# A change to a kernel

A Trainium2 kernel in Tile. Each change is traced through the code before it is run; then its result is given, and at the end why.

## The inputs

From the reference program:

~~~python
D_MODEL = 1024
BATCH = 1
SEQ = 1024
DEPTH = 1
PLE_DIM = 256
NORM_EPS = 1e-6
SSD_HEADS = 8
SSD_HEAD_DIM = 64
SSD_WIDTH = SSD_HEADS * SSD_HEAD_DIM
SSD_GROUPS = 2
SSD_STATE = 128
SSD_CONV = 4
SSD_CHUNK = 128
SSD_CONV_CH = SSD_WIDTH + 2 * SSD_GROUPS * SSD_STATE
DIFF_HEADS = 4
DIFF_QK_DIM = 32
DIFF_V_DIM = 2 * DIFF_QK_DIM
DIFF_QK_WIDTH = DIFF_HEADS * 2 * DIFF_QK_DIM
DIFF_WIDTH = DIFF_HEADS * DIFF_V_DIM
Q_BLOCK = 128
REL_BUCKETS = 32
REL_MAX_DIST = 128
MLSTM_HEADS = 4
MLSTM_HEAD_DIM = 64
MLSTM_WIDTH = MLSTM_HEADS * MLSTM_HEAD_DIM
MLSTM_CHUNK = 128
MIX_WIDTH = SSD_WIDTH + DIFF_WIDTH + MLSTM_WIDTH
FFN_HIDDEN = 256 * (-(-(8 * D_MODEL) // (3 * 256)))
IN_SPLITS = (SSD_WIDTH, SSD_CONV_CH, SSD_HEADS,
             DIFF_QK_WIDTH, DIFF_QK_WIDTH, DIFF_WIDTH,
             MLSTM_WIDTH, MLSTM_WIDTH, MLSTM_WIDTH, MLSTM_WIDTH, MLSTM_HEADS, MLSTM_HEADS)
IN_COLS = sum(IN_SPLITS)
kernel_name = "hybrid_ssd_diffattn_mlstm_trunk"
~~~

The reference program's inputs, by name, type and shape:

~~~text
x: float32 [1, 1024, 1024]
p: float32 [1, 1, 1024, 256]
norm1_w: float32 [1, 1024]
w_in: float32 [1, 1024, 3344]
ssd_conv_w: float32 [1, 4, 1024]
ssd_conv_b: float32 [1, 1024]
ssd_dt_bias: float32 [1, 8]
ssd_a_log: float32 [1, 8]
ssd_d: float32 [1, 8]
ssd_norm_w: float32 [1, 512]
diff_lq1: float32 [1, 32]
diff_lk1: float32 [1, 32]
diff_lq2: float32 [1, 32]
diff_lk2: float32 [1, 32]
diff_norm_w: float32 [1, 64]
rel_bias: float32 [32, 4]
mlstm_i_bias: float32 [1, 4]
mlstm_f_bias: float32 [1, 4]
mlstm_norm_w: float32 [1, 256]
w_out: float32 [1, 1024, 1024]
norm2_w: float32 [1, 1024]
w_ffn_gate: float32 [1, 1024, 2816]
w_ffn_up: float32 [1, 1024, 2816]
w_ffn_down: float32 [1, 2816, 1024]
ple_gate_w: float32 [1, 1024, 1024]
ple_proj_w: float32 [1, 256, 1024]
final_norm_w: float32 [1024]
~~~

## The kernel

This version passes the check below. Parts that the changes do not touch are left out, as marked.

~~~python
import math
from contextlib import ExitStack, contextmanager
import numpy as np
import concourse.bass as bass
import concourse.tile as tile
from concourse import mybir
from concourse.masks import make_identity
from concourse._compat import with_exitstack
F32 = mybir.dt.float32
F32R = mybir.dt.float32r
AF = mybir.ActivationFunctionType
ALU = mybir.AluOpType
AX = mybir.AxisListType
PSUM = bass.MemoryType.PSUM
DRAM = bass.MemoryType.DRAM
P = 128
S = 1024
D = 1024
NT = S // P
KT = D // P
H2 = 512
EPS = 1e-6
FF = 2816
NF = FF // P
C_Z, C_XBC, C_DT, C_DQ, C_DK, C_DV = 0, 512, 1536, 1544, 1800, 2056
C_MQ, C_MK, C_MV, C_MO, C_MI = 2312, 2568, 2824, 3080, 3336
SMALL = 99
def layout(i):
# ... lines 29 to 37 left out
    tiles = [w[:, c:c + P] for c in c0]
# ... lines 39 to 46 left out
    def col(v, n):
        return np.asarray(v).reshape(n, P).T
    def row(v):
        return np.broadcast_to(np.asarray(v).reshape(1, -1), (P, np.asarray(v).size))
    cwt = np.asarray(i["ssd_conv_w"])[0].reshape(4, 8, P).transpose(2, 1, 0).reshape(P, 32)
    dsk = np.asarray(i["ssd_d"])[0].reshape(4, 2).T
    o["small"] = np.concatenate([
        cwt, col(i["ssd_conv_b"], 8), col(i["ssd_norm_w"], 4), col(i["mlstm_norm_w"], 2),
        np.tile(np.asarray(i["diff_norm_w"])[0], 2)[:, None], np.repeat(dsk, 64, axis=0),
# ... lines 56 to 67 left out
class InOrder:
    def __init__(self, tc, pe):
        self.tc, self.pe, self.last = tc, pe, None
    def _behind(self, ins):
        if self.last is not None:
            self.tc.add_manual_dep(ins.ins, self.last.name, mybir.DependencyInfo(
                mybir.DependencyClass.NoSync, mybir.DependencyReason.DATA), reason="program order")
        self.last = ins.ins
        return ins
    def matmul(self, *args, **kw):
        return self._behind(self.pe.matmul(*args, **kw))
    def transpose(self, *args, **kw):
        return self._behind(self.pe.transpose(*args, **kw))
    def dma_start(self, *args, **kw):
        return self._behind(self.pe.dma_start(*args, **kw))
@with_exitstack
def trunk(ctx: ExitStack, tc: tile.TileContext, a, out):
# ... lines 85 to 87 left out
    const = ctx.enter_context(tc.tile_pool(name="const", bufs=1))
    raw = ctx.enter_context(tc.tile_pool(name="raw", bufs=1))
    stream = ctx.enter_context(tc.tile_pool(name="stream", bufs=2))
    gp = ctx.enter_context(tc.tile_pool(name="gp", bufs=4))
    ymp = ctx.enter_context(tc.tile_pool(name="ymp", bufs=2))
    dram = ctx.enter_context(tc.tile_pool(name="dram", bufs=1, space=DRAM))
    def right(name, bufs=1):
        return tc.alloc_tile_pool(name=name, bufs=bufs, side="right", reuse_waits="tile")
    def left(name, bufs=1):
        return tc.alloc_tile_pool(name=name, bufs=bufs, side="left", reuse_waits="tile")
    def psum(name, bufs):
        return tc.alloc_tile_pool(name=name, bufs=bufs, space=PSUM, reuse_waits="tile")
    ident = const.tile([P, P], F32, name="ident")
    make_identity(nc, ident)
    ones = const.tile([P, P], F32, name="ones")
    pool.memset(ones, 1.0)
    tri = const.tile([P, P], F32, name="tri")
    pool.affine_select(tri, ones, pattern=[[1, P]], compare_op=ALU.is_ge, fill=0.0, base=0, channel_multiplier=-1)
    mhalf = const.tile([P, 16], F32, name="mhalf")
    pool.memset(mhalf, -0.5)
    def split(src, hi, lo, eng):
        act.copy(hi, src)
        eng.tensor_tensor(lo, src, hi.bitcast(F32), ALU.subtract)
    def load_split(src, hi, lo, eng, pl=None, bufs=1):
        r_ = (pl or raw).tile([P] + list(hi.shape)[1:], F32, tag="raw", name="raw", bufs=bufs)
        sync.dma_start(r_, src)
        split(r_, hi, lo, eng)
    def mm3_steps(ps, pairs):
        n = len(pairs)
        for i, (lh, ll, rh, rl) in enumerate(pairs):
            pe.matmul(ps, lh, rh, start=(i == 0), stop=False)
            pe.matmul(ps, lh, rl, start=False, stop=False)
            pe.matmul(ps, ll, rh, start=False, stop=(i == n - 1))
            yield
    def mm3(ps, pairs):
        for _ in mm3_steps(ps, pairs):
            pass
    up = left("up", 4)
    def parts(half, name):
        return [[up.tile([P, 4, H2], F32R, tag="AB"[half], name=f"{name}{half}{i}{j}") for j in range(2)]
                for i in range(2)]
    uT = [parts(half, "uT") for half in range(2)]
    def uh(half, k):
        return uT[half][0][k // 4][:, k % 4, :]
    def ul(half, k):
        return uT[half][1][k // 4][:, k % 4, :]
# ... lines 134 to 136 left out
    dv = p1pre.tile([P, NT, 256], F32, name="dv")
    p0 = right("p0", 1)
    arena = ymp.tile([P, 4 * H2], F32, tag="ym", name="arena")
    used = [0]
    def carve(parts_, *shape):
        n = math.prod(shape)
        v = arena[0:parts_, used[0]:used[0] + n]
        used[0] += n
        return v if len(shape) == 1 else v.rearrange(
            "p (a b) -> p a b", b=shape[1]) if len(shape) == 2 else v.rearrange(
            "p (a b c) -> p a b c", b=shape[1], c=shape[2])
    gt = carve(P, NT, 16)
    ps0 = psum("ps0", 2)
    GW = 272
    wdvh = p0.tile([P, KT, GW], F32R, name="wdvh")
    wdvl = p0.tile([P, KT, GW], F32R, name="wdvl")
    sm = const.tile([P, SMALL], F32, name="sm")
    lq = p0.tile([P, P], F32, name="lq")
    buckets = p0.tile([32, 388], F32, name="buckets")
# ... lines 156 to 168 left out
    def rstd(ps, n, width, pl, eps=None):
        ms = pl.tile([P, width], F32, tag=f"ms{width}", name="ms", bufs=1)
        if eps is None:
            dve.tensor_scalar(ms, ps, 1.0 / n, EPS, ALU.mult, ALU.add)
        else:
            dve.scalar_tensor_tensor(ms, ps, 1.0 / n, eps, ALU.mult, ALU.add)
        rs = pl.tile([P, width], F32, tag=f"rs{width}", name="rs", bufs=1)
        pool.tensor_tensor(rs, ms, mhalf[:, :width], ALU.pow)
        return rs
    def token_rstd(sq, ps, n, pl):
        nt = sq.shape[-1] // P
        for t in range(nt):
            pe.matmul(ps[:, t:t + 1], sq[:, t * P:(t + 1) * P], ones[:, 0:1], start=True, stop=True)
        return rstd(ps[:, 0:nt], n, nt, pl)
    def spread(rs, pb):
        for t in range(rs.shape[-1]):
            pe.transpose(pb[:, t * P:(t + 1) * P], rs[:, t:t + 1].to_broadcast([P, P]), ident)
    @contextmanager
    def late(n):
        tc.cur_priority += n
        yield
        tc.cur_priority -= n
    def w_tile():
        return stream.tile([P, 2, KT, P], F32R, tag="st8", name="w")
    def split_w(src, w):
        for k in range(0, KT, 2):
            split(src[:, k:k + 2], w[:, 0, k:k + 2], w[:, 1, k:k + 2], pool)
    def load_w(src):
        w = w_tile()
        r_ = raw.tile([P, KT, P], F32, tag="raw", name="raw")
        sync.dma_start(r_, src)
        split_w(r_, w)
        return w
    KS = ((5, 6), (4, 5))
    XQ = 4
    xt = [[gp.tile([P, 4, H2], F32, tag="g8", name="xt") for _ in range(2)] for _ in range(2)]
    def x_tokens(t0, n):
        half, c = t0 // H2, slice(t0 % H2, t0 % H2 + n)
        return [xt[half][k // 4][:, k % 4, c] for k in range(KT)]
    def load_x(t0, n):
        half, m = t0 // H2, H2 // n
        for k in range(0, KT, m):
            sync.dma_start(xt[half][k // 4][:, k % 4:k % 4 + m, t0 % H2:t0 % H2 + n],
                           x[k * P:(k + m) * P, t0:t0 + n].rearrange("(i p) s -> p i s", p=P))
    def x_squares(t0, n):
        v = x_tokens(t0, n)
        ssq = p0.tile([P, n], F32, tag="ssq", name="ssq", bufs=2)
        act.activation(ssq, v[0], AF.Square)
        for k in range(1, KT):
            sq = p0.tile([P, n], F32, tag="sq", name="sq", bufs=4)
            act.activation(sq, v[k], AF.Square)
            dve.tensor_tensor(ssq, ssq, sq, ALU.add)
        return token_rstd(ssq, ps0.tile([P, 4], F32, tag="st", name="st", bufs=1), D, p0)
    def norm1(t0, n, rs):
        half, c = t0 // H2, slice(t0 % H2, t0 % H2 + n)
        pb = ps0.tile([P, n], F32, tag="rb", name="rb", bufs=1)
        spread(rs, pb)
        for k, v in enumerate(x_tokens(t0, n)):
            un = p0.tile([P, n], F32, tag="un", name="un", bufs=3)
            dve.scalar_tensor_tensor(un, v, n1w[:, k:k + 1], pb, ALU.mult, ALU.mult)
            split(un, uh(half, k)[:, c], ul(half, k)[:, c], dve)
    warm = p0.tile([P, 1], F32, name="warm")
    act.activation(warm, ones[:, 0:1], AF.Exp)
    load_x(0, 256)
    sync.dma_start(sm, a["small"][:, 0:SMALL])
    wqk = ymp.tile([P, 2, KT, P], F32, tag="ym", name="wqk")
    wdv = []
    for kk in range(0, KT, 2):
        if kk == XQ:
            load_x(256, 256)
        sync.dma_start(wqk[:, :, kk:kk + 2], a["w_tiles"][0:2, :, kk:kk + 2].rearrange("t p k c -> p t k c"))
        w_ = p0.tile([P, 2, GW], F32, tag="wdv", name="wdv", bufs=4)
        sync.dma_start(w_, a["w_dvg"][:, kk:kk + 2, :])
        wdv.append(w_)
    sync.dma_start(buckets, a["buckets"])
    sync.dma_start(lq, a["small"][:, SMALL:SMALL + P])
    load_x(H2, H2)
    skew = dram.tile([4, P * 384], F32, name="skew")
    rows = dram.tile([4, 384], F32, name="rows")
    def bias_rows():
        pb = pj.tile([4, 384], F32, tag="pj", name="pb")
        pe.matmul(pb, rb, oh, start=True, stop=True)
        bs = p0.tile([4, 384], F32, name="bs")
        act.copy(bs, pb)
        sync.dma_start(rows, bs)
        sync.dma_start(skew.rearrange("h (p u) -> p h u", u=384), rows[None].to_broadcast([P, 4, 384]))
    rs0 = x_squares(0, 256)
    wq, wk = w_tile(), w_tile()
    for k in range(0, KT, 2):
        if k == 2:
            norm1(0, 256, rs0)
        ks_ = slice(k, k + 2)
        split(wqk[:, 0, ks_], wq[:, 0, ks_], wq[:, 1, ks_], pool)
        split(wqk[:, 1, ks_], wk[:, 0, ks_], wk[:, 1, ks_], pool)
        split(wdv[k // 2], wdvh[:, ks_], wdvl[:, ks_], pool)
    q_d = [dram.tile([P, 4, S], F32, name=f"q_d{i}") for i in range(2)]
    k_d = [dram.tile([P, 4, S], F32, name=f"k_d{i}") for i in range(2)]
    def qk_evac(dst, parts_, scale):
        def evac(ps, half):
            c = slice(half * H2, (half + 1) * H2)
            t_ = gp.tile([P, 4, H2], F32, tag="g8", name="qk")
            act.activation(t_[:, 0, :], ps, AF.Copy, scale=scale)
            dve.tensor_copy(t_[:, 1, :].bitcast(F32R), t_[:, 0, :])
            dve.tensor_tensor(t_[:, 2, :], t_[:, 0, :], t_[:, 1, :], ALU.subtract)
            for r, part in enumerate(parts_):
                sync.dma_start(dst[r * 32:(r + 1) * 32, :, c].rearrange("d m s -> (d m) s"), t_[:, 1 + part, :])
        return evac
    def q_evac(hp):
        return qk_evac(q_d[hp], (0, 0, 1, 1), -(32.0 ** -0.5))
    def k_evac(hp):
        return qk_evac(k_d[hp], (0, 1, 0, 1), 1.0)
    def proj_pairs(w, half):
        return [(w[:, 0, k, :], w[:, 1, k, :], uh(half, k), ul(half, k)) for k in range(KT)]
    def dv_steps(half, t, name):
        c = slice(t * P, (t + 1) * P)
        ps = ps0.tile([P, GW], F32, tag="pd", name=name, bufs=4)
        return ps, mm3_steps(ps, [(uh(half, k)[:, c], ul(half, k)[:, c], wdvh[:, k, :], wdvl[:, k, :])
                                  for k in range(KT)])
    def dv_evac(half, t, ps):
        act.copy(dv[:, 4 * half + t, :], ps[:, 0:256])
        dve.tensor_copy(gt[:, 4 * half + t, :], ps[:, 256:272])
    pq, pk = (pj.tile([P, H2], F32, tag="pj", name=n) for n in ("pq", "pk"))
    pds = []
    for t0 in (0, 256):
        c = slice(t0, t0 + 256)
        steps = [mm3_steps(ps[:, c], [(w[:, 0, k, :], w[:, 1, k, :], uh(0, k)[:, c], ul(0, k)[:, c]) for k in range(KT)])
                 for ps, w in ((pq, wq), (pk, wk))]
# ... lines 296 to 311 left out
    pq, pk = (pj.tile([P, H2], F32, tag="pj", name=n) for n in ("pq", "pk"))
    for _ in zip(mm3_steps(pq, proj_pairs(wq, 1)), mm3_steps(pk, proj_pairs(wk, 1))):
# ... lines 314 to 317 left out
        ps, st = dv_steps(1, t, "pd")
        for _ in st:
# ... lines 320 to 326 left out
    SCB = 3
    psa = psum("psa", 2)
    def projections():
        n, w = 0, None
        while True:
# ... lines 332 to 334 left out
            else:
                w = w or load_w(a["w_tiles"][i])
                nxt = None
                for half in range(2):
                    ps = pj.tile([P, H2], F32, tag="pj", name="pj")
                    for k, _ in enumerate(mm3_steps(ps, proj_pairs(w, half))):
                        if half == 0 and k == 3:
                            nxt = next_w(n)
                        if k == 3 and rest[0]:
                            rest[0]()
                        yield 0.64
# ... lines 346 to 350 left out
    def next_w(n):
        for i, _ in jobs[n + 1:]:
            if i is not None:
                return load_w(a["w_tiles"][i])
        return None
# ... lines 356 to 358 left out
    def fill(us):
        owed[0] += us
        while owed[0] > 0 and done[0] < len(jobs):
            step()
    def step():
        if not running:
            running.append(projections())
        owed[0] -= next(running[0])
    def finish(n):
        while done[0] < n:
            step()
        owed[0] = 0.0
        if rest[0]:
            rest[0]()
            rest[0] = None
    G = (4.0, 2.5, 3.0, 3.0, 2.5)
    nacs = const.tile([P, NT, 8], F32, name="nacs")
    dtv = const.tile([P, NT, 8], F32, name="dtv")
    dst = const.tile([P, NT, 8], F32, name="dst")
    cdec = const.tile([P, NT, 8], F32, name="cdec")
    rg = const.tile([P, NT, 4], F32, name="rg")
    es = const.tile([P, NT, 4], F32, name="es")
    em = const.tile([P, NT, 4], F32, name="em")
    nlam = const.tile([P, 1], F32, name="nlam")
    acs_d = dram.tile([64, P], F32, name="acs_d")
    nmx_d = dram.tile([32, P], F32, name="nmx_d")
    wi_d = dram.tile([32, P], F32, name="wi_d")
# ... lines 386 to 408 left out
    pcs = psa.tile([P, 2, NT, 12], F32, tag="pt", bufs=6 - SCB, name="pcs")
# ... lines 410 to 422 left out
    ptr = psa.tile([P, 2, P], F32, tag="pt", bufs=6 - SCB, name="ptr")
# ... lines 424 to 426 left out
    dve.tensor_copy(acsr, ptr[0:64, 0, :])
    sync.dma_start(acs_d, acsr)
    rr = carve(32, P)
    dve.tensor_copy(rr, ptr[0:32, 1, :])
# ... lines 431 to 433 left out
    psm = psa.tile([P, 4, 64], F32, tag="pt", bufs=6 - SCB, name="psm")
# ... lines 435 to 448 left out
    dve.tensor_scalar(nmx, cmx, mpc, -1.0, ALU.max, ALU.mult)
    sync.dma_start(nmx_d, nmx)
    wir = carve(32, P)
    act.activation(wir, nmx, AF.Exp, bias=mpc)
    sync.dma_start(wi_d, wir)
    nml = carve(32, P)
    dve.tensor_copy(nml, nmx[:, 127:128].to_broadcast([32, P]))
# ... lines 456 to 470 left out
    LATE = 600
    AW = 5
    L1, L2, L3 = 200, 0, -100
    R, F = (34, 42), (2.5, 0.8, 8.0)
    SF, ME, MF = (1.9, 1.9), 0.6, (2.2, 2.2, 2.2)
    bcg, xg = [], []
    def conv_job(i, dst_, j, d):
        prev = [None]
        def evac(ps, half):
            st = p1.tile([P, 3 + H2], F32, tag="cst", name="cst", bufs=2)
            if half == 0:
                pool.memset(st[:, 0:3], 0.0)
            else:
                pool.tensor_copy(st[:, 0:3], prev[0][:, H2:H2 + 3])
            act.copy(st[:, 3:], ps)
            prev[0] = st
            if not dst_:
                dst_.extend(gp.tile([P, 4, H2], F32, tag="g8", name="conv") for _ in range(2))
            o = dst_[half][:, d, :]
            act.activation(o, ps, AF.Identity, scale=cw[:, j, 3:4], bias=cb[:, j:j + 1])
            with late(L1):
                for i in range(3):
                    dve.scalar_tensor_tensor(o, st[:, i:i + H2], cw[:, j, i:i + 1], o, ALU.mult, ALU.add)
        return i, evac
    ym = [ymp.tile([P, 4, H2], F32, tag="ym", name=f"ym{i}") for i in range(2)]
    last_exp = [None]
    asum = const.tile([P, 2, 16], F32, name="asum")
    def attention(hp):
        tb = p1.tile([P, 1280], F32, tag="tb", name="tb", bufs=2)
        pool.memset(tb[:, 256:1024], 0.0)
        for hl, o in ((0, 1024), (1, 0)):
            sync.dma_start(tb[:, o:o + 256], skew[2 * hp + hl, 127:127 + P * 383]
                           .rearrange("(p u) -> p u", u=383)[:, 0:256])
            pool.affine_select(tb[:, o + P:o + 256], tb[:, o + P:o + 256], pattern=[[-1, P]],
                               compare_op=ALU.is_ge, fill=1e30, base=0, channel_multiplier=1)
        ks = {}
        def load_keys(i):
            ks[i] = p1.tile([P, 4, H2], F32R, tag="ks", name="ks", bufs=2)
            pool.dma_start(ks[i], k_d[hp][:, :, i * H2:(i + 1) * H2])
        for qb in (range(NT - 1, -1, -1) if hp == 0 else range(NT)):
# ... lines 511 to 514 left out
            q_ = p1.tile([P, 4, P], F32R, tag="qs", name="qs", bufs=2)
            pool.dma_start(q_, q_d[hp][:, :, qb * P:(qb + 1) * P])
            def col(hl, b, qb=qb):
                return b if hl == 0 or qb == 0 else (b - (qb - 1)) % (qb + 1)
            def runs(hl):
                o = []
                for b in range(qb + 1):
                    if o and col(hl, b) == o[-1][2] + o[-1][1] and col(hl, b) % 4 and b % 4:
                        o[-1][1] += 1
                    else:
                        o.append([b, 1, col(hl, b)])
                return o
            yield pair(hp, qb, q_, dict(ks), tb, col, [runs(hl) for hl in range(2)])
    def pair(hp, qb, q_, ks, tb, col, runs):
# ... lines 529 to 533 left out
        pv = psa.tile([P, P], F32, tag="pt", bufs=6 - SCB, name="pv")
        for b1 in range(0, qb + 1, 4):
            groups = [range(b0, min(b0 + 2, qb + 1)) for b0 in range(b1, min(b1 + 4, qb + 1), 2)]
            ts = []
            for g in groups:
                tp = psa.tile([P, 2, 2, P], F32, tag="pt", bufs=6 - SCB, name="tp")
# ... lines 540 to 543 left out
                t_ = zp.tile([P, 2, 2, P], F32, tag="t2", name="aT", bufs=3)
                with late(L3):
                    act.copy(t_[:, 0:len(g)], tp[:, 0:len(g)])
                ts.append(t_)
            yield
            for g, t_ in zip(groups, ts):
                for b in g:
                    for hl in range(2):
                        h = 2 * hp + hl
                        pe.matmul(pv[hl * 64:(hl + 1) * 64, :], dv[:, b, h * 64:(h + 1) * 64], t_[:, b % 2, hl, :],
                                  start=(b == 0), stop=(b == qb))
        act.copy(ym[qb // 4][:, hp, (qb % 4) * P:(qb % 4 + 1) * P], pv)
    def scores(hp, qb, hl, q_, ks, tb, runs, e):
        kl = (qb + 1) * P
        nm = p1.tile([P, 4], F32, tag="nm", name="nm", bufs=6)
        rs0 = asum[:, qb // 4, 4 * (qb % 4) + 2 * hp + hl:4 * (qb % 4) + 2 * hp + hl + 1]
        rs = p1.tile([P, 1], F32, tag="rs", name="rs", bufs=6)
        t_ = tb[:, 1280 - kl:1280] if hl == 0 else tb[:, 0:kl] if qb else tb[:, P:2 * P]
        for m in range(2):
            hm = 2 * hl + m
            if qb >= 4:
                em_ = p1.tile([P, S], F32, tag=f"e{m}", name="e", bufs=4 - 3 * m)
            elif m == 0:
                em_ = p1.tile([P, S], F32, tag="e0", name="e", bufs=4)
# ... lines 568 to 570 left out
            for c0 in range(0, qb + 1, 4):
                ps = psa.tile([P, H2], F32, tag="sc", name="sc", bufs=SCB)
                for b, n, c in runs:
                    if c // 4 == c0 // 4:
                        pe.matmul(ps[:, (c - c0) * P:(c - c0 + n) * P], q_[:, hm, :],
                                  ks[b // 4][:, hm, (b % 4) * P:(b % 4 + n) * P], start=True, stop=True)
                cc = slice(c0 * P, min(kl, (c0 + 4) * P))
                acc = nm[:, m + c0 // 2:m + c0 // 2 + 1]
                dve.tensor_tensor_reduce(em_[:, cc], ps[:, 0:cc.stop - cc.start], t_[:, cc], 1.0, low,
                                         ALU.add, ALU.min, acc)
                low = acc
# ... lines 582 to 586 left out
        with late(L2):
            rr_ = p1.tile([P, 1], F32, tag="rr", name="rr", bufs=6)
# ... lines 589 to 592 left out
    def run_attention():
# ... lines 594 to 597 left out
        for u in range(-1, len(order)):
            new = next(pairs, None)
            us = rate[order[u][0]] * (order[u][1] + AW) if u >= 0 else F[0]
            for part in range(4):
                if part == 3 and now:
                    next(now)
                if new:
                    next(new)
                fill(us)
                if part == 3 and now:
                    next(now, None)
                for _ in part == 0 and old or ():
                    pass
            old, now = now, new
        for _ in old:
# ... lines 613 to 616 left out
    finish(len(jobs))
    with tc.issue_after(last_exp[0].ins):
        for i in range(2):
            act.activation(bcg[i], bcg[i], AF.Silu)
# ... lines 621 to 627 left out
    mq = [p2.tile([P, 2, H2], F32, name=f"mq{i}") for i in range(2)]
    mk = [p2.tile([P, 2, H2], F32, name=f"mk{i}") for i in range(2)]
    v1 = p2.tile([P, NT, 4, 65], F32, name="v1")
    pool.memset(v1[:, :, :, 64:65], 1.0)
    def mx(shape, name):
        return psx.tile([P] + shape, F32, tag="mx", name=name)
    p2a = right("p2a", 1)
    def copy_job(i, dst_, j, scale):
        def evac(ps, half):
            act.activation(dst_[half][:, j, :], ps, AF.Copy, scale=scale)
        return i, evac
    def v_job(i, j):
        def evac(ps, half):
            st = zp.tile([P, H2], F32, tag="t2", name="vst", bufs=3)
            act.copy(st, ps)
            def by_token():
                tp = mx([4, P], "vtp")
                for b in range(4):
                    pe.transpose(tp[:, b, :], st[:, b * P:(b + 1) * P], ident)
                dve.tensor_copy(v1[:, 4 * half:4 * half + 4, 2 * j:2 * j + 2, 0:64],
                                tp.rearrange("p b (h e) -> p b h e", h=2))
            return by_token
        return i, evac
    state = [None, None]
    cst = [p2.tile([P, 4, 65], F32, name=f"cst{i}") for i in range(2)]
    for i in range(2):
        pool.memset(cst[i], 0.0)
    def ssd_chunk(c, g):
        half, cc = c // 4, slice((c % 4) * P, (c % 4 + 1) * P)
        hs = slice(4 * g, 4 * g + 4)
        xT = xg[half][:, 2 * g:2 * g + 2, cc]
        bT = bcg[half][:, g, cc]
        cT = bcg[half][:, 2 + g, cc]
        ar = p2a.tile([P, 4, P], F32, tag="ar", name="ar", bufs=3)
        sync.dma_start(ar, acs_d[c * 8 + 4 * g:c * 8 + 4 * g + 4, :].rearrange("(o h) l -> o h l", o=1)
                       .to_broadcast([P, 4, P]))
        dm = p2a.tile([P, 4, P], F32, tag="dm", name="dm", bufs=3)
# ... lines 665 to 669 left out
        cbm = p2a.tile([P, P], F32, tag="cbm", name="cbm", bufs=2)
# ... lines 671 to 675 left out
        xdt = p2a.tile([P, 4, 64], F32, tag="xdt", name="xdt", bufs=3)
# ... lines 677 to 680 left out
        if c < NT - 1:
            pb_ = mx([P], "pb_")
            pe.transpose(pb_, bT, ident)
            bn = p2a.tile([P, P], F32, tag="bn", name="bn", bufs=2)
            act.copy(bn, pb_)
            xds = p2a.tile([P, 4, 64], F32, tag="xds", name="xds", bufs=2)
            dve.tensor_tensor(xds, xdt, dst[:, c, hs, None].to_broadcast([P, 4, 64]), ALU.mult)
        yield
        py = mx([2, P], "py")
# ... lines 690 to 697 left out
        if c < NT - 1:
            pst = mx([4, 64], "pst")
            pe.matmul(pst, bn, xds, start=True, stop=True)
            new = p2a.tile([P, 4, 64], F32, tag="prev", name="prev", bufs=4)
# ... lines 702 to 712 left out
    def pipeline(units, lag, fills):
        units = list(units)
        n = len(units)
        for u in range(n + lag * (len(fills) - 1)):
            for i, us in enumerate(fills):
                if 0 <= u - lag * i < n:
                    next(units[u - lag * i])
                    fill(us)
    def mlstm_chunk(c):
        half, cc = c // 4, slice((c % 4) * P, (c % 4 + 1) * P)
        qT = mq[half][:, :, cc]
        kT = mk[half][:, :, cc]
        w = p2.tile([P, 4, P], F32, tag="w", name="w", bufs=2)
        sync.dma_start(w, nmx_d[c * 4:(c + 1) * 4, :].rearrange("(o h) l -> o h l", o=1).to_broadcast([P, 4, P]))
        pool.affine_select(w, w, pattern=[[0, 4], [1, P]], compare_op=ALU.is_ge, fill=-1e30, base=0,
                           channel_multiplier=-1)
        wi = p2.tile([P, 2, P], F32, tag="wi", name="wi", bufs=2)
        wsrc = wi_d[c * 4:(c + 1) * 4, :].rearrange("(j i) l -> i j l", i=2)
        for i in range(2):
            sync.dma_start(wi[i * 64:(i + 1) * 64], wsrc[i:i + 1].to_broadcast([64, 2, P]))
        for h in range(4):
            act.activation(w[:, h, :], w[:, h, :], AF.Exp, bias=rg[:, c, h:h + 1])
        wv = w.rearrange("p (j i) l -> p j i l", i=2)
        for i in range(2):
            r = slice(i * 64, (i + 1) * 64)
            pqk = mx([2, P], "pqk")
            for j in range(2):
# ... lines 740 to 744 left out
        if c > 0:
            qw = p2.tile([P, 2, P], F32, tag="qw", name="qw", bufs=2)
            pool.tensor_tensor(qw, qT, wi, ALU.mult)
        if c < NT - 1:
            ke = p2.tile([P, 4, 64], F32, tag="ke", name="ke", bufs=2)
# ... lines 750 to 759 left out
        if c < NT - 1:
# ... lines 761 to 766 left out
            for h in range(4):
                r = slice((h % 2) * 64, (h % 2 + 1) * 64)
                if c == 0:
                    dve.tensor_copy(new[r, h, :], pc[r, h // 2, :])
# ... lines 771 to 773 left out
        den = p2.tile([P, 4], F32, tag="den", name="den", bufs=2)
# ... lines 775 to 778 left out
        ht = p2.tile([P, 4, 64], F32, tag="ht", name="ht", bufs=2)
        dve.tensor_tensor(ht, pn[:, :, 0:64], den[:, :, None].to_broadcast([P, 4, 64]), ALU.mult)
        sq = p2.tile([P, 4, 64], F32, tag="hsq", name="hsq", bufs=1)
        dve.tensor_tensor(sq, ht, ht, ALU.mult)
        ss = p2.tile([P, 4], F32, tag="hss", name="hss", bufs=2)
# ... lines 784 to 786 left out
        yield
        ph = mx([2, P], "ph")
        for j in range(2):
            pe.transpose(ph[:, j, :], ht[:, 2 * j:2 * j + 2, :], ident)
        for j in range(2):
            act.activation(ym[half][:, 2 + j, cc], ph[:, j, :], AF.Copy, scale=mnw[:, j:j + 1])
        yield
    nj = len(jobs)
# ... lines 795 to 804 left out
    sel = const.tile([P, 2], F32, name="sel")
# ... lines 806 to 808 left out
    dnw8 = const.tile([P, 1], F32, name="dnw8")
    dve.tensor_scalar(dnw8, dnw, 1.0 - (0.8 - 0.6 * math.exp(0.0)), None, ALU.mult)
    def z_job(j):
        def evac(ps, half):
            zt = t2("zt")
            act.activation(zt, ps, AF.Tanh, scale=0.5)
            dve.scalar_tensor_tensor(zt, zt, 1.0, ps, ALU.add, ALU.mult)
            y = xg[half][:, j, :]
            dve.scalar_tensor_tensor(y, zt, 0.5, y, ALU.mult, ALU.mult)
        return 18 + j, evac
    og = {}
    def o_job(j):
        def evac(ps, half):
            og[half, j] = t2("og", "og", 4)
            act.activation(og[half, j], ps, AF.Tanh, scale=0.5)
            dve.tensor_scalar(og[half, j], og[half, j], 0.5, 0.5, ALU.mult, ALU.add)
            if j == 1:
                with late(LATE * half):
                    o_gate(half)
                    split_y(half, ym[half], 1)
        return 22 + j, evac
    def o_gate(half):
        for j in range(2):
            y = ym[half][:, 2 + j, :]
            dve.tensor_tensor(y, y, og[half, j], ALU.mult)
    def ms_tile():
        return psn.tile([P, H2], F32, tag="ms", name="ms", bufs=1)
    def attention_norm(half):
        ps = ms_tile()
        for j in range(2):
            sq = zp.tile([P, H2], F32, tag="t2", name="sq", bufs=3)
            act.activation(sq, ym[half][:, j, :], AF.Square)
            for t in range(4):
                pe.matmul(ps[:, 4 * t + 2 * j:4 * t + 2 * j + 2], sq[:, t * P:(t + 1) * P], sel, start=True, stop=True)
# ... lines 843 to 845 left out
        for j in range(2):
            rx = zp.tile([P, 4, 2, 64], F32, tag="t2", name="rx", bufs=3)
# ... lines 848 to 851 left out
            for t in range(4):
                pe.transpose(pb[:, t * P:(t + 1) * P], rx[:, t].rearrange("p i d -> p (i d)"), ident)
            o = ym[half][:, j, :]
            dve.scalar_tensor_tensor(o, o, dnw8, pb, ALU.mult, ALU.mult)
        yield
# ... lines 857 to 871 left out
    yT = [None, None]
    def split_y(half, src, i):
        if yT[half] is None:
            yT[half] = parts(half, "yT")
        for j in range(4):
            split(src[:, j, :], yT[half][0][i][:, j, :], yT[half][1][i][:, j, :], dve)
    ht_ = [[None, None], [None, None]]
    free8 = [(gp, "g8"), (gp, "g8"), (gp, "g8"), (ymp, "ym")]
    def load_h(half, jj):
        pl_, tg_ = free8[2 * half + jj]
        ht_[half][jj] = pl_.tile([P, 4, H2], F32, tag=tg_, name=f"h{half}{jj}")
        sync.dma_start(ht_[half][jj], x[jj * H2:(jj + 1) * H2, half * H2:(half + 1) * H2]
                       .rearrange("(i p) s -> p i s", p=P))
    p2c = right("p2c", 1)
    def t2(name, tag="t2", bufs=4):
        return p2c.tile([P, H2], F32, tag=tag, name=name, bufs=bufs)
# ... lines 888 to 890 left out
    def ssd_norm_job(half):
        return None, lambda: next(sn[half])
    def y_job(half):
        def ready():
            with late(LATE * half):
                next(sn[half])
                split_y(half, xg[half], 0)
        return None, ready
# ... lines 899 to 903 left out
    for u in range(NT + 2):
        for i, us in enumerate(MF):
            if 0 <= u - i < NT:
                next(chunks[u - i])
                fill(us)
        if u > 0 and extra:
            next(extra.pop(0))
            fill(ME)
# ... lines 912 to 917 left out
    for j in range(8):
        if j in (0, 7):
            w_ = stream.tile([P, 2, KT, P], F32R, tag="st8", name="wo")
            load_split(a["w_out"][j], w_[:, 0], w_[:, 1], dve)
        else:
            r_ = p3.tile([P, KT, P], F32, tag="raw", name="raw", bufs=3)
            sync.dma_start(r_, a["w_out"][j])
            w_ = p3.tile([P, 2, KT, P], F32R, name=f"wo{j}")
            split(r_, w_[:, 0], w_[:, 1], dve)
        wo.append(w_)
    pso = psum("pso", 1)
    def h(half, j):
        return ht_[half][j // 4][:, j % 4, :]
    h_d = [[dram.tile([P, 4, H2], F32, name=f"h_d{half}{jj}") for jj in range(2)] for half in range(2)]
    sq2 = {}
    def norm2(half, stat, wide):
        rs = token_rstd(sq2[half], stat(), D, const)
        yield
        pb = wide()
        spread(rs, pb)
        for k in range(8):
            dve.scalar_tensor_tensor(h(half, k), h(half, k), n2w[:, k:k + 1], pb, ALU.mult, ALU.mult)
            yield
    def block(pl, tag, name, bufs=4):
        return [pl.tile([P, 4, H2], F32R, tag=tag, name=name + x, bufs=bufs) for x in "hl"]
    def split_block(src, blk, k, eng):
        split(src, blk[0][:, k, :], blk[1][:, k, :], eng)
    B = {}
    for half in range(2):
        if half == 1:
            with late(LATE):
                for jj in range(2):
                    load_h(1, jj)
            n2 = norm2(0, ms_tile, lambda: pso.tile([P, H2], F32, tag="rb2", name="rb2", bufs=1))
        order = (0, 7, 1, 2, 3, 4, 5, 6)
        for j in order:
            ps = pso.tile([P, H2], F32, tag="po", name="po", bufs=3)
            mm3(ps, [(wo[j][:, 0, f], wo[j][:, 1, f], yT[half][0][f // 4][:, f % 4, :], yT[half][1][f // 4][:, f % 4, :])
                     for f in (0, 1, 2, 3, 4, 5, 6, 7)])
            dve.tensor_tensor(h(half, j), h(half, j), ps, ALU.add)
            if j == order[0]:
                ssq = zp.tile([P, H2], F32, tag="ssq", name="ssq", bufs=1)
                act.activation(ssq, h(half, j), AF.Square)
            else:
                sq = zp.tile([P, H2], F32, tag="t2", name="sq", bufs=3)
                act.activation(sq, h(half, j), AF.Square)
                pool.tensor_tensor(ssq, ssq, sq, ALU.add)
            act.dma_start(h_d[half][j // 4][:, j % 4, :], h(half, j))
            if half == 1 and j == order[0]:
                next(n2)
            if half == 1 and j == order[1]:
                B[1], B[2] = block(up, "A", "B11"), block(up, "A", "B21")
                for k, _ in enumerate(n2):
                    split_block(h(0, k), B[1 + k // 4], k % 4, dve)
        sq2[half] = ssq
    pso.release()
    psn.release()
    p3.release()
    pj.release()
    p4 = right("p4", 1)
    psf = psum("psf", 1)
    NP = NF // 2
    opd = {i: dram.tile([P, NP, H2], F32, name=f"opd{i}") for i in range(1, 8)}
    def sub(out_, x0, x1, eng=None):
        (eng or dve).tensor_tensor(out_, x0, x1, ALU.subtract)
    def w8_slots():
        yield gp, "g8", 4
        yield ymp, "ym", 2
        for _ in range(2):
            yield p4, "T", 6
        while True:
            for sl in ((gp, "g8", 4), (gp, "g8", 4), (gp, "g8", 4), (ymp, "ym", 2), (gp, "g8", 4), (ymp, "ym", 2)):
                yield sl
    slots = w8_slots()
    def w8(name):
        pl, tag, bufs = next(slots)
        return pl.tile([P, 2, 2, 4, P], F32R, tag=tag, name=name, bufs=bufs)
    A = {}
    def first_weights(f, sA):
        r_ = stream.tile([P, 2, KT, P], F32, tag="st8", name="rgu", bufs=2)
        sync.dma_start(r_, a["w_gu"][f])
        a11, a12, a21, a22 = r_[:, 0, 0:4], r_[:, 0, 4:8], r_[:, 1, 0:4], r_[:, 1, 4:8]
        def part(i, t, eng):
            A[f, i] = t
            return t[:, 0], t[:, 1], eng
        X, Y = w8("wX"), w8("wY")
        split(a11, *part(1, X[:, 1], dve))
        split(a12, *part(2, Y[:, 0], pool))
        yield
        dve.tensor_tensor(sA, a21, a22, ALU.add)
        split(sA, *part(5, X[:, 0], dve))
        yield
        sub(sA, sA, a11)
        split(sA, *part(6, Y[:, 1], dve))
        yield
        Z = w8("wZ")
        sub(sA, a12, sA)
        split(sA, *part(3, Z[:, 0], dve))
        yield
        sub(a11, a11, a21)
        split(a11, *part(7, Z[:, 1], pool))
        yield
        if f % 2 == 0:
            V[0] = w8("wV")
        split(a22, *part(4, V[0][:, f % 2], pool))
        yield
    V = [None]
    bank, kept = {}, {}
    def acc(ps, w, b, first, last):
        for k in range(4):
            pe.matmul(ps, w[:, 0, k, :], b[0][:, k, :], start=first and k == 0, stop=False, skip_group_check=True)
            pe.matmul(ps, w[:, 0, k, :], b[1][:, k, :], start=False, stop=False, skip_group_check=True)
            pe.matmul(ps, w[:, 1, k, :], b[0][:, k, :], start=False, stop=last and k == 3, skip_group_check=True)
    def keep(f, i, ps):
        pl, tag, bufs = (zp, "t2", 3) if i == 6 else (p4, "ot", 8)
        kept[f, i] = pl.tile([P, H2], F32, tag=tag, name=f"c{i}", bufs=bufs)
        act.copy(kept[f, i], ps)
    def product(f, i):
        store = pool if f >= NF - 2 else sync
        if i in (1, 2, 5):
            tag, bufs = {1: ("a", 3), 2: ("b", 2), 5: ("c", 3)}[i]
            bank[f, tag] = psf.tile([P, H2], F32, tag=tag, name=tag, bufs=bufs)
        ps = bank[f, {1: "a", 6: "a", 7: "a", 4: "a", 2: "b", 5: "c", 3: "c"}[i]]
        acc(ps, A[f, i], B[i], i in (1, 2, 5), i in (2, 3, 4))
        if i in (1, 5, 6):
            keep(f, i, ps)
        elif i in (2, 3):
            g = kept[f, 1 if i == 2 else 6]
            dve.tensor_tensor(g, g, ps, ALU.add)
            act.activation(g, g, AF.Silu)
        elif i == 7:
            u, g = kept[f, 5], kept[f, 6]
            dve.tensor_tensor(u, u, ps, ALU.add)
            dve.tensor_tensor(u, u, g, ALU.mult)
            if f % 2:
                store.dma_start(opd[3][:, f // 2, :], u)
            if f % 2 and f > 1:
                pair_sums(f, store)
        else:
            g = kept[f, 1]
            dve.tensor_tensor(g, g, ps, ALU.mult)
            store.dma_start(opd[1 + f % 2][:, f // 2, :], g)
            if f % 2:
                if f == 1:
                    pair_sums(f, store)
                sub(kept[f, 6], g, kept[f, 5])
                store.dma_start(opd[4][:, f // 2, :], kept[f, 6])
    def pair_sums(f, store):
        b11, b12, b22 = kept[f - 1, 1], kept[f - 1, 5], kept[f, 5]
        for t_, o, x0, x1 in ((5, b11, b12, b11), (7, b12, b22, b12), (6, b22, b22, b11)):
            sub(o, x0, x1)
            store.dma_start(opd[t_][:, f // 2, :], o)
    sA2 = raw.tile([P, 2, 4, P], F32, tag="raw", name="sA", bufs=1)
    fw = [first_weights(f, sA2[:, f]) for f in range(2)]
    def both(i):
        for f in range(2):
            product(f, i)
    for _ in range(3):
        for w_ in fw:
            next(w_)
    product(0, 1)
    wide = lambda: psf.tile([P, H2], F32, tag="c", name="rb2", bufs=3)
    n2 = norm2(1, wide, wide)
    next(n2)
    product(0, 2)
    B[5], B[3] = block(up, "B", "T1"), block(up, "B", "B22")
    for k in range(4):
        next(n2)
        sub(h(0, k), h(1, k), h(0, k))
        split_block(h(0, k), B[5], k, dve)
    product(1, 1)
    product(1, 2)
    both(5)
    B[6] = block(p4, "T", "T2", 6)
    for k in range(4):
        next(n2)
        sub(h(0, k), h(1, 4 + k), h(0, k))
        split_block(h(0, k), B[6], k, dve)
    both(6)
    for k in range(4):
        split_block(h(1, 4 + k), B[3], k, pool)
    for k in range(4):
        sub(h(0, 4 + k), h(0, 4 + k), h(0, k))
    for w_ in fw:
        next(w_)
    both(3)
    B[7] = block(p4, "T", "T3", 6)
    for k in range(4):
        sub(h(1, k), h(1, 4 + k), h(1, k))
        split_block(h(1, k), B[7], k, dve)
    for w_ in fw:
        next(w_)
    both(7)
    B[4] = block(p4, "T", "T4", 6)
    for k in range(4):
        split_block(h(0, 4 + k), B[4], k, dve)
    for w_ in fw:
        for _ in w_:
            pass
    last = [(0, 4), (1, 4)]
    for f in range(2, NF):
        sA = raw.tile([P, 4, P], F32, tag="raw", name="sA", bufs=1)
        for _ in first_weights(f, sA):
# ... lines 1121 to 1128 left out
    for fi in last:
        product(*fi)
    psf.release()
    p4.release()
    p4 = right("p4b", 1)
    psd = psum("psd", 1)
    w2 = a["w_down"].rearrange("(k i p) c -> i k p c", i=2, k=NP)
    ar = [up.tile([P, 2, 2, H2], F32, tag="BBAAAABB"[k], name="ar", bufs=4) if k < 8 else
          p4.tile([P, 2, 2, H2], F32, tag="ar", name="ar", bufs=3) for k in range(NP)]
    def load_a(i, k, eng):
        if i in (1, 2):
            eng.dma_start(ar[k][:, i - 1, 0], w2[i - 1, k, :, 0:H2])
        elif i == 5:
            eng.dma_start(ar[k][:, :, 1], w2[:, k, :, H2:].rearrange("i p c -> p i c"))
    def load_four(src, k0, pl, tag, eng):
        n = min(4, NP - k0)
        t_ = pl.tile([P, 4, H2], F32, tag=tag, name="four", bufs=2)
        eng.dma_start(t_[:, 0:n], src)
        return t_
    def units():
        while True:
            yield from [(gp, "g8", 4), (ymp, "ym", 2)] + [(p4, "u8", 3)] * 3
    unit_slots = [units()]
    def unit(i, k, b, a21):
        pl, tag, bufs = next(unit_slots[0])
        t_ = pl.tile([P, 2, 2, H2], F32R, tag=tag, name="un", bufs=bufs)
        a11, s_, a12, a22 = (ar[k][:, x, y] for x in range(2) for y in range(2))
# ... lines 1156 to 1161 left out
        elif i == 3:
            sub(s_, a12, s_)
        split({1: a11, 2: a12, 5: s_, 6: s_, 7: a11, 3: s_, 4: a22}[i], t_[:, 0, 0], t_[:, 0, 1], dve)
        split(b, t_[:, 1, 0], t_[:, 1, 1], dve)
        return t_
    pd = {}
    goal = {1: (0, 0), 2: (0, 0), 5: (1, 1), 6: (1, 0), 7: (1, 1), 3: (1, 0), 4: (0, 1)}
    loads = InOrder(tc, sync)
    came = {(1, 7): (0, 0), (2, 6): (1, 1), (5, 6): (1, 0), (7, 6): (0, 1)}
    for i in (1, 2, 5, 6, 7, 3, 4):
        tag = "a" if i in (1, 6, 7, 4) else "b"
        eng = loads
        if i == 1:
            pd["b"] = [psd.tile([P, H2], F32, tag="b", name="pd", bufs=4) for _ in range(4)]
        if i in (1, 5):
            pd[tag] = [psd.tile([P, H2], F32, tag=tag, name="pd", bufs=4) for _ in range(4)]
        if i == 4:
            unit_slots[0] = iter(lambda: (p4, "u8", 3), None)
        for k in range(NP):
            if k % 4 == 0:
                n = min(4, NP - k)
                bs = load_four(opd[i][:, k:k + n, :], k, *((p4, "wr") if i == 4 else (stream, "st8")), eng)
                as_ = load_four(w2[0, k:k + n, :, H2:].rearrange("k p c -> p k c"), k, p4, "wr", eng) if i == 7 else None
            load_a(i, k, eng)
            t_ = unit(i, k, bs[:, k % 4], as_ and as_[:, k % 4])
            for j in range(4):
                js = slice(j * P, (j + 1) * P)
                ps = pd[tag][j]
                pe.matmul(ps, t_[:, 0, 0, js], t_[:, 1, 0], start=i in (1, 2, 5) and k == 0, stop=False, skip_group_check=True)
                pe.matmul(ps, t_[:, 0, 0, js], t_[:, 1, 1], start=False, stop=False, skip_group_check=True)
                pe.matmul(ps, t_[:, 0, 1, js], t_[:, 1, 0], start=False, stop=i in (2, 3, 4) and k == NP - 1,
                          skip_group_check=True)
                if k == NP - 1:
# ... lines 1195 to 1197 left out
            if i == 1 and k == 6:
                for half in range(2):
                    for jj in range(2):
                        pl_, tg_ = free8[2 * half + jj]
                        ht_[half][jj] = pl_.tile([P, 4, H2], F32, tag=tg_, name=f"h{half}{jj}")
# ... lines 1203 to 1205 left out
            if i == 4 and k == 2:
                pr0 = raw.tile([P, 2, H2], F32, tag="raw", name="pr", bufs=1)
                sync.dma_start(pr0, p[:, H2:S].rearrange("(i p) s -> p i s", p=P))
                pp0 = ymp.tile([P, 2, 2, H2], F32R, tag="ym", name="pp0")
                ph_ = {H2: (pp0[:, 0], pp0[:, 1])}
                split(pr0, *ph_[H2], dve)
                wph, wpl = (stream.tile([P, 2, D], F32R, tag="st8", name=nm) for nm in ("wph", "wpl"))
                for kk in range(2):
                    load_split(a["ple_proj_w"][kk * P:(kk + 1) * P, :], wph[:, kk], wpl[:, kk], dve)
            if i == 4 and k == 5:
                wg = [gp.tile([P, 2, KT, P], F32R, tag="g8", name="wg")]
                load_split(a["ple_gate_w"][0], wg[0][:, 0], wg[0][:, 1], dve)
    psd.release()
    p4.release()
    p5 = right("p5", 1)
    pse = psum("pse", 1)
    def load_p(t0, n):
        pr = raw.tile([P, 2, n], F32, tag="raw", name="pr", bufs=1)
        sync.dma_start(pr, p[:, t0:t0 + n].rearrange("(i p) s -> p i s", p=P))
        return pr
    def split_p(t0, n, pr):
        pp_ = ymp.tile([P, 2, 2, n], F32R, tag="ym", name="pp_")
        ph_[t0] = (pp_[:, 0], pp_[:, 1])
        split(pr, *ph_[t0], dve)
    for j in range(1, 8):
        r_ = (raw if j % 2 else p5).tile([P, KT, P], F32, tag="raw", name="raw", bufs=1)
        sync.dma_start(r_, a["ple_gate_w"][j])
        wg.append(p5.tile([P, 2, KT, P], F32R, name=f"wg{j}"))
        split(r_, wg[j][:, 0], wg[j][:, 1], dve)
    hT = [None, None]
    for half in (1, 0):
        hT[half] = parts(half, "hT")
        with late(LATE * (1 - half)):
            for k in range(8):
                split(h(half, k), hT[half][0][k // 4][:, k % 4, :], hT[half][1][k // 4][:, k % 4, :], dve)
    groups = ((512, 512), (0, 256), (256, 256))
    def final_norm(t0, n, sums):
        half, cs = t0 // H2, slice(t0 % H2, t0 % H2 + n)
        nt = n // P
        ms = const.tile([P, nt], F32, tag=f"ms{nt}", name="ms", bufs=1)
        rs = const.tile([P, nt], F32, tag=f"rs{nt}", name="rs", bufs=1)
        for i, sq in enumerate(sums):
            st = pse.tile([P, 4], F32, tag="st", name="st", bufs=1)
# ... lines 1249 to 1251 left out
                dve.tensor_scalar(ms, st[:, 0:nt], 1.0 / D, EPS, ALU.mult, ALU.add)
            else:
                dve.scalar_tensor_tensor(ms, st[:, 0:nt], 1.0 / D, ms, ALU.mult, ALU.add)
        pool.tensor_tensor(rs, ms, mhalf[:, :nt], ALU.pow)
        yield
        pb = pse.tile([P, n], F32, tag="rb3", name="rb3", bufs=1)
        spread(rs, pb)
        for j in range(8):
            hj = h(half, j)[:, cs]
            dve.scalar_tensor_tensor(hj, hj, fnw[:, j:j + 1], pb, ALU.mult, ALU.mult)
            (act if t0 == 256 and j % 2 else sync).dma_start(out[j * P:(j + 1) * P, t0:t0 + n], hj)
        yield
    pend = None
    for t0, n in groups:
        half, cs = t0 // H2, slice(t0 % H2, t0 % H2 + n)
        last = t0 == 256
        if t0 != H2:
            split_p(t0, n, load_p(t0, n))
        ph, pl = ph_[t0]
        for j in range(8):
            js = slice(j * P, (j + 1) * P)
            pp = pse.tile([P, n], F32, tag="pp", name="pp", bufs=2)
            mm3(pp, [(wph[:, k, js], wpl[:, k, js], ph[:, k, :], pl[:, k, :]) for k in range(2)])
            pg = pse.tile([P, n], F32, tag="pg", name="pg", bufs=3)
            mm3(pg, [(wg[j][:, 0, k], wg[j][:, 1, k], hT[half][0][k // 4][:, k % 4, cs],
                      hT[half][1][k // 4][:, k % 4, cs]) for k in range(KT)])
            sg = zp.tile([P, n], F32, tag="t2", name="sg", bufs=3)
            act.activation(sg, pg, AF.Sigmoid)
            dve.tensor_tensor(sg, sg, pp, ALU.mult)
            hj = h(half, j)[:, cs]
            dve.tensor_tensor(hj, hj, sg, ALU.add)
            if j == 0:
                ssq = (p5 if t0 == 0 else zp).tile([P, n], F32, tag="ssq", name="ssq", bufs=1)
                act.activation(ssq, hj, AF.Square)
            else:
                sq = zp.tile([P, n], F32, tag="t2", name="sq", bufs=3)
                act.activation(sq, hj, AF.Square)
                if j < 7 or not last:
                    (dve if j == 7 else pool).tensor_tensor(ssq, ssq, sq, ALU.add)
            if j in (0, 1) and pend:
                next(pend)
        pend = final_norm(t0, n, [ssq, sq] if last else [ssq])
    for _ in pend:
        pass
    pse.release()
    p5.release()
    zp.release()
    up.release()
_INS = ["x", "p", "buckets", "w_dvg", "w_tiles", "w_out", "w_gu", "w_down",
        "ple_gate_w", "ple_proj_w", "small"]
def kernel(**inputs):
    import concourse.bacc as _bacc
# ... lines 1304 to 1308 left out
    for name in _INS:
        arr = laid[name]
        arrays[f"in_{name}_dram"] = arr
        args[name] = nc.dram_tensor(f"in_{name}_dram", arr.shape, mybir.dt.from_np(arr.dtype),
                                    kind="ExternalInput").ap()
    res = nc.dram_tensor("out_0_dram", (D, S), F32, kind="ExternalOutput").ap()
    with _tile.TileContext(nc) as tc:
        trunk(tc, args, res)
    r = _run(nc, [arrays], core_ids=[0])
    return np.ascontiguousarray(r.results[0]["out_0_dram"].T).reshape(1, S, D)
~~~

## The check

Each version is built for the chip and then run in the instruction-level simulator with its race detector on. The run must end, and the outputs must be finite and agree with the reference within bounds. A version can fail by a data race, a semaphore race, a deadlock, NaN or inf, wrong values, a read of memory that it has not written, or a refusal by the build. The simulator fills memory that was never written with NaN and refuses most reads of bytes that still belong to an earlier tile. Tile gives a tile its slot at its first write; tiles of one tag take their slots in the order in which the code first writes them, while other ready work may be reordered; a deadlock over slots is found when the kernel is built. The race detector takes semaphore waits and drains, with what follows from them, as order. Queue order serves between TensorE's matmuls and transposes, except in the row-tile case below; on another engine it does not order a compute instruction's write after an earlier compute instruction's read, whatever the distance. It also counts as data races, when nothing orders them, two engines on one PSUM bank and 32-partition quadrant, reads included; two matmuls from different row tiles of one tiling mode into one bank and quadrant; and two Pool instructions in which different Q7 cores both read or both write the same 16 partitions, the cores being counted from each operand's start partition. A wait on an engine's compute instruction covers its earlier compute instructions. Most reads of SBUF or PSUM bytes last written under another tensor's name are refused, padding included.

## Change 1, to the kernel above

~~~diff
--- before.py
+++ after.py
@@ -981,9 +981,7 @@
     def sub(out_, x0, x1, eng=None):
         (eng or dve).tensor_tensor(out_, x0, x1, ALU.subtract)
     def w8_slots():
-        yield gp, "g8", 4
-        yield ymp, "ym", 2
-        for _ in range(2):
+        for _ in range(4):
             yield p4, "T", 6
         while True:
             for sl in ((gp, "g8", 4), (gp, "g8", 4), (gp, "g8", 4), (ymp, "ym", 2), (gp, "g8", 4), (ymp, "ym", 2)):
@@ -1067,6 +1065,27 @@
         for t_, o, x0, x1 in ((5, b11, b12, b11), (7, b12, b22, b12), (6, b22, b22, b11)):
             sub(o, x0, x1)
             store.dma_start(opd[t_][:, f // 2, :], o)
+    pp_d = dram.tile([P, 4, H2], F32, name="pp_d")
+    def load_parts(src):
+        rs_ = [p4.tile([P, H2], F32, tag="ot", name="praw", bufs=8) for _ in range(2)]
+        for k, r_ in enumerate(rs_):
+            sync.dma_start(r_, src[k * P:(k + 1) * P, :])
+        return rs_
+    def parts_of(rs_, pl, tag, bufs, name):
+        t_ = pl.tile([P, 2, 2, H2], F32R, tag=tag, name=name, bufs=bufs)
+        for k, r_ in enumerate(rs_):
+            split(r_, t_[:, 0, k], t_[:, 1, k], dve)
+        return t_
+    emb = parts_of(load_parts(p[:, H2:S]), gp, "g8", 4, "emb")
+    wemb = parts_of(load_parts(a["ple_proj_w"][:, 0:H2]), ymp, "ym", 2, "wemb")
+    def embed(j):
+        ps = psf.tile([P, H2], F32, tag="b", name="pp", bufs=2)
+        js = slice(j * P, (j + 1) * P)
+        mm3(ps, [(wemb[:, 0, k, js], wemb[:, 1, k, js], emb[:, 0, k], emb[:, 1, k]) for k in range(2)])
+        o = p4.tile([P, H2], F32, tag="ot", name="ppo", bufs=8)
+        with late(-LATE):
+            act.copy(o, ps)
+        sync.dma_start(pp_d[:, j, :], o)
     sA2 = raw.tile([P, 2, 4, P], F32, tag="raw", name="sA", bufs=1)
     fw = [first_weights(f, sA2[:, f]) for f in range(2)]
     def both(i):
@@ -1087,7 +1106,10 @@
         split_block(h(0, k), B[5], k, dve)
     product(1, 1)
     product(1, 2)
+    embed(0)
     both(5)
+    for j in range(1, 4):
+        embed(j)
     B[6] = block(p4, "T", "T2", 6)
     for k in range(4):
         next(n2)
@@ -1270,8 +1292,14 @@
         ph, pl = ph_[t0]
         for j in range(8):
             js = slice(j * P, (j + 1) * P)
-            pp = pse.tile([P, n], F32, tag="pp", name="pp", bufs=2)
-            mm3(pp, [(wph[:, k, js], wpl[:, k, js], ph[:, k, :], pl[:, k, :]) for k in range(2)])
+            if t0 == H2 and j == 0:
+                ppl = ymp.tile([P, 4, n], F32, tag="ym", name="ppl")
+                sync.dma_start(ppl, pp_d)
+            if t0 == H2 and j < 4:
+                pp = ppl[:, j, :]
+            else:
+                pp = pse.tile([P, n], F32, tag="pp", name="pp", bufs=2)
+                mm3(pp, [(wph[:, k, js], wpl[:, k, js], ph[:, k, :], pl[:, k, :]) for k in range(2)])
             pg = pse.tile([P, n], F32, tag="pg", name="pg", bufs=3)
             mm3(pg, [(wg[j][:, 0, k], wg[j][:, 1, k], hT[half][0][k // 4][:, k % 4, cs],
                       hT[half][1][k // 4][:, k % 4, cs]) for k in range(KT)])
~~~

### Trace

1. The diff in order.
 - `w8_slots`: the first four weight tiles all come from `p4` tag "T" (6 slots) instead of gp, ymp, T, T.
 - New DRAM tile `pp_d` [128,4,512]; `load_parts` takes four "ot" tiles (8 slots); `emb` goes to gp "g8" (4 slots), `wemb` to ymp "ym" (2 slots).
 - `embed(j)`: PSUM tag "b" (2 banks), one "ot" tile `ppo`, an early-priority ACT copy, a sync DMA into `pp_d[:, j, :]`.
 - `embed(0)` before `both(5)`, `embed(1..3)` after it.
 - Last phase, `t0 == H2`: `ppl` [128,4,512] in ymp "ym" is loaded from `pp_d` at j=0; j=0..3 use it instead of the `pp` matmuls; j=4..7 keep them.

2. "T" slots. The first `next` on each generator gives X0, Y0, X1, Y1: four T tiles. `B[6] = block(p4, "T", "T2", 6)` takes two more, so all six are full. `B[7]` needs two. X0 holds A[0,1] and A[0,5]; Y0 holds A[0,2] and A[0,6]. Their last readers are in `both(6)`, written before `B[7]`, and no product up to `both(6)` needs B[7]. `B[4]` then takes the remaining two of these four slots; the readers of X1 and Y1 (A[1,1], A[1,5], A[1,2], A[1,6]) also end in `both(6)`. There is no cycle here.

3. Slots of `emb` and `wemb`. From `free8`, ht[0][0], ht[0][1] and ht[1][0] are in g8 and ht[1][1] is in ym. That leaves one g8 and one ym slot, those that X0 and Y0 used before. `emb` and `wemb` are 2*2*512*4 = 8192 bytes per partition, the size of the other tiles of those tags, so nothing grows. Z0 is now the first g8 weight. It needs `emb` released, or ht[0][0] after `sub(h(0, 4 + k), h(0, 4 + k), h(0, k))`. Both are done with before Z0 is written: `embed(3)` stands before `both(6)`, and Z0 after it. Z1 takes the other. V0 takes ht[1][0] or ht[0][1], last read by the splits for B[7] and B[4], all before `V[0] = w8("wV")`. X for f=2 takes a ym slot, that of `wemb` or ht[1][1]; both are free by then. This closes.

4. "ot" slots. First writes in order: praw x4, kept[0,1], kept[1,1], ppo0, kept[0,5], kept[1,5], ppo1, ppo2, ppo3. The first eight fill the tag. kept[1,5] and ppo1..3 reuse the four praw slots, which the splits have released. The four kept tiles live until `pair_sums` at i=4, and the others drain by DMA, so eight slots suffice. The negative `late(-LATE)` makes the copy urgent, yet the order of first writes within the tag holds, and `act.copy(o, ps)` still depends on its matmuls.

5. PSUM "b". Does any open accumulation live there? `product(f, 2)` starts and stops in its own bank and `dve.tensor_tensor(g, g, ps, ALU.add)` reads it. `embed(0)` takes bank[0,"b"] after that read, `embed(1)` the other bank, and so on. Each `mm3` has start at its first matmul, so the bits of the earlier tile do not matter, as the Trainium skill's PSUM page says of the first matmul in a group. Only ACT reads the result. This closes.

6. Values and operands. `p[:, H2:S]` is cut in two blocks of 128 rows by 512 columns, the same data as `pr0`. The columns `0:H2` of `ple_proj_w` cover j=0..3. The pair order `(wh, wl, eh, el)` fits `mm3_steps`. `embed(j)` writes `pp_d[:, j, :]`, and all four slices are written before `sync.dma_start(ppl, pp_d)` reads them under that name. In `dve.tensor_tensor(sg, sg, pp, ALU.mult)` an SBUF `pp` of [128,512] is legal on VectorE.

7. The ym slots in the last phase. `ymp` has `bufs=2`, and `ppl` gives no other count. What is live when `ppl` is first written?
 - In the down phase at i=1, k=6, `ht_[half][jj] = pl_.tile(...)` runs for all four. Index 3 gives (ymp, "ym"), so ht[1][1] takes one ym slot. The lines that fill it are left out, but `h(1, 4..7)` is read later by `split(h(half, k), ...)`, by `dve.tensor_tensor(hj, hj, sg, ALU.add)` and by `final_norm`.
 - At i=4, k=2, `pp0 = ymp.tile([P, 2, 2, H2], F32R, tag="ym", name="pp0")` takes the other. `unit_slots[0] = iter(lambda: (p4, "u8", 3), None)` keeps units out of ym during i=4.
 Both slots are held on entry to the group t0=512.

8. Can one be freed before the DMA of `ppl`? `ph, pl = ph_[t0]` is `pp0` for t0=512. `pp0` is read by `mm3(pp, ...)` for j=4, 5, 6 and 7, all written after `ppl`. ht[1][1] is read at j=4..7 and then by `final_norm(512, ...)`. So the DMA needs either the j=7 embedding matmuls or the final norm of that half to be finished first.

9. Could the scheduler hoist the j=4..7 matmuls ahead of `ppl`? They read only `wph`, `wpl` and `pp0`, so j=4 and j=5 could fill the two `pp` banks. j=6 needs the bank of j=4, released by `dve.tensor_tensor(sg, sg, pp, ALU.mult)` at j=4. That `sg` is a "t2" tile (3 slots), and first writes in the tag go sg0, sg1, sq1, sg2, sq2 and so on. sq1 is `Square(hj)` after hj took sg1, and sg1 is multiplied by `ppl[:, 1, :]`. Hence sg2, and with it sg4, cannot be written before `ppl` is loaded. The j=6 matmuls wait for `ppl`, and `ppl` waits for the j=7 matmuls.

10. The other way out, ht[1][1]: its last access is in `final_norm(512, ...)`, which needs `ssq` over j=0..7 and thus sg0 times `ppl[:, 0, :]`. That too waits for `ppl`. The cycle closes on both slots.

11. Remaining place: `split_p(0, 256, ...)` asks for a ym slot in the next group. It is written after the t0=512 group and does not help.

12. Weighing. The products phase balances, and its riskiest new sharing, `B[7]` on slots of the first weight tiles, closes by `both(6)` standing before it. No race or wrong value was found ahead. The ym tag, by contrast, is asked for a third tile while `pp0` and ht[1][1] both have readers that depend on it. This holds in any order of ready work, so the expected outcome is a slot deadlock reported while the kernel is built.

Verdict before the run: it deadlocks (chance of passing: 4 in 100).

### Result

The version deadlocked.

~~~text
DeadlockException: Deadlock detected!
Tile ppl_10147 (needed by I-10148, InstDMACopy from kernel.py::1297) is waiting for a slot of tag 'ym' of pool 'ymp' (bufs=2); all of that tag's slots are held by h11_8703, pp0_9902.
Tile pr_10778 (needed by I-10779, InstDMACopy from kernel.py::1246) is waiting for a slot of tag 'raw' of pool 'raw' (bufs=1); all of that tag's slots are held by pr_10432.
Tile pg_10322 (needed by I-10323, InstMatmult from kernel.py::78) is waiting for a slot of tag 'pg' (without tag= or offset=, a tile's tag is its name) of pool 'pse' (bufs=3); all of that tag's slots are held by pg_10212, pg_10244, pg_10283.
If the tiles on a line above must be live at the same time, raise bufs= for their tag or give some of them another tag.
  line 1343, in kernel: with _tile.TileContext(nc) as tc:
~~~

## Trying a fix

Steps 7 to 10 found this. The ym line of the message names `ppl_10147` as the waiter and `h11_8703` and `pp0_9902` as holders of both slots. The waits on 'raw' and 'pg' belong to `pr_10778` and `pg_10322`. The repair must give the reloaded columns room outside ym.

~~~diff
--- before.py
+++ after.py
@@ -1293,9 +1293,7 @@
         for j in range(8):
             js = slice(j * P, (j + 1) * P)
-            if t0 == H2 and j == 0:
-                ppl = ymp.tile([P, 4, n], F32, tag="ym", name="ppl")
-                sync.dma_start(ppl, pp_d)
             if t0 == H2 and j < 4:
-                pp = ppl[:, j, :]
+                pp = p5.tile([P, n], F32, tag="ppl", name="ppl", bufs=1)
+                sync.dma_start(pp, pp_d[:, j, :])
             else:
                 pp = pse.tile([P, n], F32, tag="pp", name="pp", bufs=2)
~~~

Each load of 2048 bytes per partition waits only for the previous j's multiply, which needs no later load, so the cycle is gone. In `p5`, seven `wg` tiles take 57344 bytes, `raw` 4096, `ssq` 1024 and `ppl` 2048: 64512, against 65536 for the eight slots of the released `p4b`. The main risk is a fault in the products phase that the build error hid; steps 2 to 6 speak against one. Chance of passing: 87 in 100.

The patched version passed the check.

The pass confirms that `ppl` fits in `p5` and that the cycle over "ym" is gone; the patched version was not run on a chip. The patch cures the fault for the check. It gives up the single load and lets no two slices be held at once. The forecast's "waits only for the previous j's multiply" is too narrow: each load also waits for its `pp_d` store. Room outside ym is also not the only repair to consider, as "must" has it: the message itself offers a higher `bufs=` for the tag, which was not tried and whose space was not counted.

## Why change 1 failed

The deciding rule, from the stated check, is that a tile's first write needs a free slot of its tag, so when all slots are held, at least one holder must be able to finish without the tile that waits. Here neither could. Before the change nothing in the t0=512 group asked for "ym": `pp` came from PSUM, and `if t0 != H2` skips `split_p`. The next request was that of the following group, and `pp0` had its last reader before it.

On a chip. The build stops while the instructions are being ordered, so no program exists and nothing reaches a chip.

The trace in hindsight. Steps 7 to 10 decided it: they named both holders and closed each way out. Step 7 left open only the lines that fill ht[1][1]; the message confirms that it holds the slot.

Step 2 places the last readers of all four first weight tiles in `both(6)`. That holds for Y0 and Y1; X0 and X1 are last read in `both(5)`, by the products of A[0,5] and A[1,5]. Both stand before `B[7]`, so the closing holds.

Step 4 has one slip: "The four kept tiles live until `pair_sums` at i=4". `pair_sums` reads kept[0,1], kept[0,5] and kept[1,5]; kept[1,1] and kept[1,5] are both read afterwards, by `sub(kept[f, 6], g, kept[f, 5])`. The count of eight slots, filled by four praw, kept[0,1], kept[1,1], ppo0 and kept[0,5], still holds.

The patched version keeps the sharing of "T", "ot", "g8" and bank "b" examined in steps 2 to 5, so its pass supports those closings in the simulator.

To carry over. When a change adds a tile to a tag whose slots are all held late in a kernel, list each holder's uses, and check whether any of them depends on the new tile, directly or, for example, through other tags such as small PSUM or scratch ones or through an order that the kernel fixes, as `InOrder` does. One holder whose uses can all finish without the new tile is enough to free a slot for it.
